# A change to a kernel

A Trainium2 kernel in raw Bass. Each change is traced through the code before it is run; then its result is given, and at the end why.

## The inputs

From the reference program:

~~~python
D_MODEL = 2048
BATCH = 1
SEQ = 256
DEPTH = 1
MEM_LEN = 256
CHUNK = 64
EPS = 1e-6
GLA_HEADS = 4
GLA_DK = D_MODEL // 16
GLA_DV = D_MODEL // 8
GLA_QK = GLA_HEADS * GLA_DK
GLA_V = GLA_HEADS * GLA_DV
GLA_RANK = 16
GLA_TAU = 16.0
GDN_HEADS = 8
GDN_DK = D_MODEL // 16
GDN_DV = D_MODEL // 16
GDN_QK = GDN_HEADS * GDN_DK
GDN_V = GDN_HEADS * GDN_DV
CONV_W = 4
XA_HEADS = 4
XA_DH = D_MODEL // 8
XA_W = XA_HEADS * XA_DH
N_BRANCH = 3
D_FF = ((8 * D_MODEL // 3 + 255) // 256) * 256
IN_SIZES = (GLA_QK, GLA_QK, GLA_V, GLA_RANK, GLA_V,
            2 * GDN_QK + GDN_V, GDN_HEADS, GDN_HEADS, GDN_V,
            XA_W, N_BRANCH * D_MODEL)
W_IN_COLS = sum(IN_SIZES)
kernel_name = "hybrid_gla_gdn_memxattn_macaron"
_drawn_inputs = setup_inputs
def setup_inputs(seed: int = 0) -> dict:
    key = jax.random.key(seed)
    ks = iter(list(jax.random.split(key, 40)))
    L = DEPTH
    def dense(shape, fan_in):
        return jax.random.normal(next(ks), shape, jnp.float32) * (fan_in ** -0.5)
    def gain(n):
        return 1.0 + 0.02 * jax.random.normal(next(ks), (L, n), jnp.float32)
    x = jax.random.normal(next(ks), (BATCH, SEQ, D_MODEL), jnp.float32)
    mem = jax.random.normal(next(ks), (BATCH, MEM_LEN, D_MODEL), jnp.float32)
    dt = jnp.exp(jax.random.uniform(next(ks), (L, GDN_HEADS), jnp.float32,
                                    jnp.log(1e-3), jnp.log(1e-1)))
    gdn_dt_bias = dt + jnp.log(-jnp.expm1(-dt))
    gdn_a_log = jnp.log(jax.random.uniform(next(ks), (L, GDN_HEADS), jnp.float32, 1.0, 16.0))
    return {
        "x": x,
        "mem": mem,
        "n_ffn1_pre": gain(D_MODEL),
        "w_ffn1_gu": dense((L, D_MODEL, 2 * D_FF), D_MODEL),
        "w_ffn1_down": dense((L, D_FF, D_MODEL), D_FF),
        "n_ffn1_post": gain(D_MODEL),
        "n_mix_pre": gain(D_MODEL),
        "w_in": dense((L, D_MODEL, W_IN_COLS), D_MODEL),
        "gla_w_lr2": dense((L, GLA_RANK, GLA_QK), GLA_RANK),
        "gla_b_lr": 0.1 * jax.random.normal(next(ks), (L, GLA_QK), jnp.float32),
        "gla_norm": gain(GLA_DV),
        "gdn_conv": dense((L, CONV_W, 2 * GDN_QK + GDN_V), CONV_W),
        "gdn_a_log": gdn_a_log,
        "gdn_dt_bias": gdn_dt_bias,
        "gdn_norm": gain(GDN_DV),
        "mem_norm": gain(D_MODEL),
        "w_mem_kv": dense((L, D_MODEL, 2 * XA_W), D_MODEL),
        "w_up_gla": dense((L, GLA_V, D_MODEL), GLA_V),
        "w_up_gdn": dense((L, GDN_V, D_MODEL), GDN_V),
        "w_up_xa": dense((L, XA_W, D_MODEL), XA_W),
        "w_out": dense((L, D_MODEL, D_MODEL), D_MODEL),
        "n_mix_post": gain(D_MODEL),
        "n_ffn2_pre": gain(D_MODEL),
        "w_ffn2_gu": dense((L, D_MODEL, 2 * D_FF), D_MODEL),
        "w_ffn2_down": dense((L, D_FF, D_MODEL), D_FF),
        "n_ffn2_post": gain(D_MODEL),
    }
def setup_inputs(seed=0):
    import zlib
    import numpy as np
    out = dict(_drawn_inputs(seed))
    spreads = {}
    factors = {'n_ffn1_pre': 2.868,
     'n_ffn1_post': 4.085,
     'gla_norm': 132.684,
     'gdn_norm': 132.445,
     'mem_norm': 29.717,
     'n_mix_post': 3.944,
     'n_ffn2_pre': 18.825,
     'n_ffn2_post': 93.76,
     'gla_b_lr': 2.807}
    for name, (base, spread) in spreads.items():
        noise = np.random.default_rng([zlib.crc32(name.encode()), seed]).standard_normal(out[name].shape)
        drawn = base * np.exp(spread * noise) if base else spread * noise
        out[name] = __import__('jax').numpy.asarray(drawn.astype(out[name].dtype))
    for name, factor in factors.items():
        out[name] = (out[name] * factor).astype(out[name].dtype)
    return out
~~~

## The kernel

This version passes the check below. Parts that the changes do not touch are left out, as marked.

~~~python
import math
import concourse.bass as bass
from concourse import mybir
from contextlib import ExitStack
D = 2048
SEQ = 256
P = 128
NT = SEQ // P
D_FF = ((8 * D // 3 + 255) // 256) * 256
CW = 512
UK = 2
RING = 4
LOOK = RING
EPS = 1e-6
GLA_H, GLA_DK, GLA_DV = 4, D // 16, D // 8
GLA_TAU = 16.0
GDN_H, GDN_D = 8, D // 16
XA_H, XA_D = 4, D // 8
GLA_QK, GLA_V, RANK = GLA_H * GLA_DK, GLA_H * GLA_DV, 16
GDN_W = GDN_H * GDN_D
XA_W = XA_H * XA_D
TAPS = 4
NEG = -1e30
IN_GQ = 0
IN_GK = IN_GQ + GLA_QK
IN_GV = IN_GK + GLA_QK
IN_LR = IN_GV + GLA_V
IN_GR = IN_LR + RANK
IN_DQ = IN_GR + GLA_V
IN_DK = IN_DQ + GDN_W
IN_DV = IN_DK + GDN_W
IN_B = IN_DV + GDN_W
IN_A = IN_B + GDN_H
IN_DZ = IN_A + GDN_H
IN_XQ = IN_DZ + GDN_W
IN_GATE = IN_XQ + XA_W
KT_D = D // P
KT_F = D_FF // P
KT_O = GLA_V // P
U_D, U_F, U_O = KT_D // UK, KT_F // UK, KT_O // UK
N_GU = D_FF // CW
NG = 4
PHASES = [("gu1", N_GU * 2 * U_D), ("down1", 4 * U_F), ("mem", 4 * U_D), ("proj", NG * 4 * U_D),
          ("gates0", 6 * U_D), ("up0", 6 * U_O), ("gates1", 6 * U_D), ("up1", 6 * U_O),
          ("out", 4 * U_D), ("gu2", N_GU * 2 * U_D), ("down2", 4 * U_F)]
CHUNKS = {"gu1": 2 * N_GU, "down1": 4, "mem": 4, "proj": 4 * NG, "gates0": 6, "up0": 6, "gates1": 6,
          "up1": 6, "out": 4, "gu2": 2 * N_GU, "down2": 4}
UB, QB = {}, {}
# ... lines 49 to 53 left out
N_UNITS = _u
STEP_AT = ([0, 1, None, 2, 3, 4, 5, None] + list(range(6, 26)) + [None, 26, None] + 32 * [None])
TAKE_AT = [U_D - 1, 2 * U_D - 1, STEP_AT.index(22) + 2, 4 * U_D - 1, 5 * U_D - 1, 6 * U_D - 1]
T_X, T_ACT1, T_MEM, T_U, T_M, T_H2, T_ACT2 = 0, 4, 15, 19, 23, 27, 31
R_X, R_MEM, R_D1, R_H1, R_OUT, R_H2, R_D2 = range(7)
LOADED = 48
NORMS = [(R_X, None), (R_MEM, None), (R_D1, None), (R_H1, None), (R_OUT, 0), (R_OUT, 1), (R_H2, None), (R_D2, 0), (R_D2, 1)]
SKEW = RING
SPLIT_SMALL = 20
ONCE = {"act_once": ("wsm_hi", "small_T_ready", "small_out", "tanh_b", "lrT_ready", "softplus", "exp_g", "exp_rest"),
        "pe_once": ("small_done", "small_rows", "lrT_done", "gsum_done"),
        "dve_once": ("wsm_lo", "beta", "a_bias", "softplus_sum", "logdecay", "g_out", "g_rest", "neg_beta")}
LOG_SCALE = -0.5 * math.log(GDN_D)
def hybrid_layer(nc, a, out, h_dram, mk_dram, mv_dram):
# ... lines 68 to 70 left out
    ALU = mybir.AluOpType
    ACT = mybir.ActivationFunctionType
    AXX = mybir.AxisListType.X
    ds = bass.ds
    with ExitStack() as ctx:
        def sb(name, shape, dt=fp32):
            return ctx.enter_context(nc.sbuf_tensor(name, shape, dt))
        def overlay(*groups):
            made = {}
            most, size = 0, {fp32: 4, f32r: 4}
            for group in groups:
                total = 0
                with ExitStack() as c:
                    for name, shape, dt in group:
                        made[name] = c.enter_context(nc.sbuf_tensor(name, shape, dt))
# ... lines 86 to 93 left out
        def sem(name):
            if name not in sems:
                sems[name] = ctx.enter_context(nc.semaphore(name))
            return sems[name]
        def once(name):
            for of, names in ONCE.items():
                if name in names:
                    return sem(of), names.index(name) + 1
# ... lines 102 to 136 left out
        ov = overlay(
            [("nat", [P, NT, D], fp32), ("res", [P, 2, NT, CW], fp32)],
            [("pr", [P, 4, NT, CW], fp32), ("yr", [P, 10, SEQ], fp32)],
            [("gates", [P, 6, NT, CW], fp32)])
        nat, res, pr, yr, gates = (ov[k] for k in ("nat", "res", "pr", "yr", "gates"))
        conv = yr[:, 0:6, :]
        rn = yr[:, 6:10, :].rearrange("p a b -> p (a b)")
# ... lines 144 to 152 left out
        def halves(v, l, h):
            return v.rearrange("p u (b h m) -> p u b h m", h=2, m=1 << l)[:, :, :, h, :]
# ... lines 155 to 159 left out
        masks = sb("masks", [P, 8, P])
        ident = masks[:, 0, :]
        ones = sb("ones", [P, P])
        tri = sb("tri", [P, P])
# ... lines 164 to 192 left out
        acc = ctx.enter_context(nc.psum_tensor("acc", [P, 2, NT, CW], fp32))
        mix = ctx.enter_context(nc.psum_tensor("mix", [P, 4, CW], fp32))
        def m4(b):
            return mix[:, b, :].rearrange("p (u n) -> p u n", n=P)
        def m2(b):
            return mix[:, b, :].rearrange("p (u n) -> p u n", n=SEQ)
        def units(w):
            return w.rearrange("(u k p) n -> u p k n", k=UK, p=P)
        w_gu = [units(a["w_ffn1_gu"][0]), units(a["w_ffn2_gu"][0])]
        w_dn = [units(a["w_ffn1_down"][0]), units(a["w_ffn2_down"][0])]
        w_in, w_kv, w_o = units(a["w_in"][0]), units(a["w_mem_kv"][0]), units(a["w_out"][0])
        w_up = [units(a[k][0]) for k in ("w_up_gla", "w_up_gdn", "w_up_xa")]
        tok = lambda v: v.rearrange("(t p) n -> p t n", p=P)
        x_v, mem_v, out_v = tok(a["x"][0]), tok(a["mem"][0]), tok(out[0])
        h_v = tok(h_dram)
        mk_v = mk_dram.rearrange("(k p) m -> p k m", p=P)
        mv_v = tok(mv_dram)
        hi_ready, lo_ready, unit_used = sem("hi_ready"), sem("lo_ready"), sem("unit_used")
        raw_full = [sem(f"raw_full{s}") for s in range(RING)]
        acc_out = [sem("acc_out0"), sem("acc_out1")]
        t_done, t_hi, t_lo = sem("t_done"), sem("t_hi"), sem("t_lo")
        def half_tiles(count):
            return 2 * count
        def at(base, i, per, j):
            return base + i * per + j
        def norm_at(k, t=None):
            return NORMS.index((k, t)) + 1
        def groups_done(eng, count):
            for name in ("gdn_lo", "gla_lo", "xa_lo"):
                eng.wait_ge(sem(name), count + 1)
        block = ctx.enter_context(nc.Block())
        @block.sync
        def _(sp):
            def load(n, j, pieces):
                s = j % RING
                if not isinstance(n, int) or n >= RING:
                    sp.wait_ge(lo_ready, n - RING + 1)
                col, left = 0, LOADED
                for src in pieces:
                    w = src.shape[-1]
                    inc = left if src is pieces[-1] else 16
                    left -= inc
                    sp.dma_start(raw[:, s, :, col:col + w], src).then_inc(raw_full[s], inc)
                    col += w
            def load_gu(f):
                def step(i):
                    for j in range(2 * U_D):
                        load(at(UB[f"gu{f + 1}"], i, 2 * U_D, j), j,
                             [w_gu[f][j % U_D][:, :, ds(i * CW + j // U_D * D_FF, CW)]])
                step(0)
                with sp.Fori(1, N_GU) as i:
                    step(i)
            def load_down(f):
                with sp.Fori(0, 2) as i:
                    for j in range(2 * U_F):
                        load(at(UB[f"down{f + 1}"], i, 2 * U_F, j), j,
                             [w_dn[f][j % U_F][:, :, ds(i * (2 * CW) + j // U_F * CW, CW)]])
            def load_gates(p):
                with sp.Fori(0, 2) as i:
                    for j in range(3 * U_D):
                        load(at(UB[f"gates{p}"], i, 3 * U_D, j), j,
                             [w_in[j % U_D][:, :, ds(i * CW + (IN_GATE + j // U_D * D + 2 * p * CW), CW)]])
            def load_up(p):
                with sp.Fori(0, 2) as i:
                    for j in range(3 * U_O):
                        load(at(UB[f"up{p}"], i, 3 * U_O, j), j,
                             [w_up[j // U_O][j % U_O][:, :, ds(i * CW + 2 * p * CW, CW)]])
            sp.dma_start(vec[0:KT_D, :], a["n_ffn1_pre"].rearrange("o (k p) -> (o k) p", p=P)).then_inc(sem("gain_in"), 16)
            load_gu(0)
            load_down(0)
            with sp.Fori(0, 2) as i:
                for j in range(2 * U_D):
                    load(at(UB["mem"], i, 2 * U_D, j), j, [w_kv[j % U_D][:, :, ds(i * CW + j // U_D * XA_W, CW)]])
            with sp.Fori(0, NG) as g:
                for j in range(4 * U_D):
                    cols = [[(IN_DQ, 256), (IN_DK, 256)], [(IN_DV, 256), (IN_DZ, 256)],
                            [(IN_GQ, 128), (IN_GK, 128), (IN_GV, 256)], [(IN_GR, 256), (IN_XQ, 256)]][j // U_D]
                    load(at(UB["proj"], g, 4 * U_D, j), j,
                         [w_in[j % U_D][:, :, ds(g * w + o, w)] for o, w in cols])
            load_gates(0)
            load_up(0)
            load_gates(1)
            load_up(1)
            with sp.Fori(0, 4) as i:
                for j in range(U_D):
                    load(at(UB["out"], i, U_D, j), j, [w_o[j][:, :, ds(i * CW, CW)]])
            load_gu(1)
            load_down(1)
            for t in range(NT):
                for c in range(4):
                    if t == 0:
                        sp.wait_ge(sem("h_first"), 4 + c + 1)
                    else:
                        sp.wait_ge(sem("h_ready"), 8 + c + 1)
                    sp.dma_start(out_v[:, t, c * CW:(c + 1) * CW], nat[:, t, c * CW:(c + 1) * CW]).then_inc(sem("out_stored"), 16)
            sp.wait_ge(sem("out_stored"), 8 * 16)
        @block.gpsimd
        def _(pl):
            made = [0]
            def const(ins):
                ins.then_inc(sem("consts"), 1)
                made[0] += 1
                pl.wait_ge(sem("consts"), made[0])
            def select(t, op, fill, base, pattern, mult):
                const(pl.affine_select(out=t, in_=t, compare_op=op, fill=fill, base=base,
                                       pattern=pattern, channel_multiplier=mult))
            const(pl.memset(ident, 0.0))
            select(ident, ALU.not_equal, 1.0, 0, [[-1, P]], 1)
            const(pl.memset(halfn[:, :], -0.5))
            const(pl.memset(cst[:, 0:1], EPS))
# ... lines 303 to 332 left out
            for dst, src in ((gnorm[:, :], a["gla_norm"].broadcast_to([P, GLA_DV])),
# ... lines 334 to 336 left out
                pl.dma_start(dst, src).then_inc(sem("small_in"), 16)
            def rsqrt(k, half=False, t=None):
                n = norm_at(k, t)
                ts = slice(0, NT) if t is None else slice(t, t + 1)
                pl.wait_ge(sem("norm_sum"), n)
                f = 4.0 if half else 1.0
                pl.tensor_scalar(rsw[:, k, ts], ssum[:, k, ts], f / D, f * EPS, ALU.mult, ALU.add).then_inc(sem("norm_mean"), 1)
                pl.wait_ge(sem("norm_mean"), n)
                pl.tensor_tensor(rs[:, k, ts], rsw[:, k, ts], halfn[:, ts], ALU.pow).then_inc(sem("norm_rs"), 1)
            def store_h(b, c):
                pl.wait_ge(sem("h_ready"), 4 * b + c + 1)
                pl.dma_start(h_v[:, :, c * CW:(c + 1) * CW], nat[:, :, c * CW:(c + 1) * CW]).then_inc(sem("h_stored"), 16)
            def fetch(c):
                if c == 0:
                    pl.wait_ge(unit_used, UB["mem"])
                if c >= 2:
                    pl.wait_ge(sem("h_ready"), c - 1)
                pl.dma_start(res[:, c % 2], x_v[:, :, c * CW:(c + 1) * CW]).then_inc(sem(f"res_in{c % 2}"), 16)
                pl.dma_start(post_a[:, c % 2], a["n_ffn1_post"][:, c * CW:(c + 1) * CW].broadcast_to([P, CW])).then_inc(sem(f"res_in{c % 2}"), 16)
            def fetch_block(b, post):
                pl.dma_start(block_post[b][:, :], post.broadcast_to([P, D])).then_inc(sem("post_in"), 16)
                pl.wait_ge(sem("h_stored"), 4 * b * 16)
                pl.dma_start(block_res[b][:, :, :], h_v).then_inc(sem("h_in"), 16)
# ... lines 360 to 387 left out
            with pl.Fori(0, NG) as g:
                groups_done(pl, g)
                pl.dma_start(mkh[:, :, :], mk_v[:, ds(g * 2, 2), :]).then_inc(sem("mkv_in"), 16)
                pl.dma_start(mvh[:, :, :], mv_v[:, :, ds(g * 256, 256)]).then_inc(sem("mkv_in"), 16)
                pl.dma_start(lr2g[:, :], a["gla_w_lr2"][0][:, ds(g * P, P)]).then_inc(sem("mkv_in"), 16)
                pl.memset(att[:, :, :, :], 0.0).then_inc(sem("att_zero"), 1)
                pl.wait_ge(sem("group_consts"), g * 3 + 3)
# ... lines 395 to 423 left out
        def _(pe):
# ... lines 425 to 437 left out
            def chunk(n0, j0, count, hi, lo, par, before, between=None, skip=0, skew=0):
                for j in range(skip, count - skew):
                    unit(n0 + j, j0 + j, hi, lo, UK * j, par, j == 0, j == count - 1, before)
                    if between is not None:
                        between(j0 + j)
# ... lines 443 to 479 left out
            def transposed(tq, src, pair, free=0):
                if not isinstance(tq, int) or tq - free > 0:
                    pe.wait_ge(t_lo, half_tiles(tq - free))
                v = mix[:, 2 * pair:2 * pair + 2, :].rearrange("p b (k s) -> p (b k) s", s=SEQ)
                for blk in range(4):
                    for t in range(NT):
                        ins = nc.tensor.transpose(v[:, blk, t * P:(t + 1) * P], src[:, t, blk * P:(blk + 1) * P], ident)
                ins.then_inc(t_done, 1)
            def gu(f, i, first):
                base, q = UB[f"gu{f + 1}"], QB[f"gu{f + 1}"] // 2
                def between(j):
                    if j == 2 and not first:
                        pe.wait_ge(acc_out[1], q + i)
                        transposed((T_ACT1, T_ACT2)[f] - 1 + i, nat[:, :, CW:2 * CW], 0)
                    if first and j < U_D - 1:
                        pe.wait_ge(t_lo, half_tiles((T_X, T_H2)[f]) + j + 2)
                    if first and f == 0 and j == U_D:
                        pe.wait_ge(sem("vecs_in"), 5 * 16)
                        nc.tensor.transpose(mix[:, 3, 0:4 * KT_D + 4], vec[:, :], ident[0:4 * KT_D + 4, 0:4 * KT_D + 4])
                        nc.tensor.transpose(mix[:, 3, P:P + TAPS * 24], convn[:, :],
                                            ident[0:TAPS * 24, 0:TAPS * 24]).then_inc(sem("vecT_done"), 1)
                if first:
                    front(f, q)
                    pe.wait_ge(t_lo, half_tiles((T_X, T_H2)[f]) + SKEW + 1)
                for half in range(2):
                    chunk(at(base, i, 2 * U_D, half * U_D), half * U_D, U_D, x_hi, x_lo, half, q + i, between,
                          skip=SKEW if first and half == 0 else 0)
            def first_rows(f, c):
                if f == 0:
                    pe.wait_ge(sem(f"x_in{c}"), 16)
                else:
                    pe.wait_ge(sem("h_first"), c + 1)
                v = mix[:, 2 * c:2 * c + 2, :].rearrange("p b (k s) -> p (b k) s", s=SEQ)
                for blk in range(4):
                    ins = nc.tensor.transpose(v[:, blk, 0:P], nat[:, 0, c * CW + blk * P:c * CW + (blk + 1) * P], ident)
                ins.then_inc(sem("first_done"), 1)
            def second_rows(f, c):
                if f == 0:
                    pe.wait_ge(sem(f"x_in{4 + c}"), 16)
                else:
                    pe.wait_ge(sem("h_ready"), 4 + c + 1)
                v = mix[:, 2 * c:2 * c + 2, :].rearrange("p b (k s) -> p (b k) s", s=SEQ)
                for blk in range(4):
                    ins = nc.tensor.transpose(v[:, blk, P:2 * P], nat[:, 1, c * CW + blk * P:c * CW + (blk + 1) * P], ident)
                ins.then_inc(t_done, 1)
            def norm_chunk(f, c):
                if f == 0:
                    pe.wait_ge(sem(f"x_in{c}"), 16)
                else:
                    pe.wait_ge(sem("h_ready"), 4 + c + 1)
                transposed((T_X, T_H2)[f] + c, nat[:, :, c * CW:(c + 1) * CW], c % 2, min(c, 1))
            def down(f):
                base, q = UB[f"down{f + 1}"], QB[f"down{f + 1}"] // 2
                def between(j):
                    if j == 2 and i == 0:
                        pe.wait_ge(acc_out[1], q)
                        transposed((T_ACT1, T_ACT2)[f] + N_GU - 1, nat[:, :, CW:2 * CW], 0)
                    if f == 0 and i == 0 and j in (3, 8, 13, 18):
                        c = (j - 3) // 5
                        pe.wait_ge(sem(f"mem_in{c % 2}"), 16 * (c // 2 + 1))
                        transposed(T_MEM + c, res[:, c % 2], c % 2)
                    if i == 0 and j == U_F - 3:
                        pe.wait_ge(t_lo, half_tiles((T_ACT1, T_ACT2)[f] + N_GU))
# ... lines 543 to 593 left out
            def mixer_steps(slot, g):
# ... lines 595 to 640 left out
                if j == 6:
                    need("vb_ready")
                    for h in range(2):
                        for t in range(NT):
# ... lines 645 to 647 left out
                            nc.tensor.matmul(m4(0)[:, u, :], kt, qt, start=True, stop=True)
                            ins = nc.tensor.transpose(m4(1)[:, u, :], kt, ident)
                    ins.then_inc(sem("kk_done"), 1)
                    need("prob_ready")
                    for mt in range(2):
                        for t in range(NT):
                            ins = nc.tensor.transpose(m2(3)[:, mt, t * P:(t + 1) * P], prob[:, t, mt * P:(mt + 1) * P], ident)
                    ins.then_inc(sem("xa_pT"), 1)
                if j == 7:
                    need("l_ready")
                    for u in range(4):
                        ins = nc.tensor.transpose(m4(0)[:, u, :], lmat[:, u, :], ident)
                    ins.then_inc(sem("ux_done"), 1)
                    need("probT_ready")
# ... lines 662 to 666 left out
                for l in range(1, 7):
                    if j == 6 + 2 * l:
                        need("xt_ready", g * 6 + l)
                        need("lleft_ready", g * 6 + l)
                        for h in range(2):
                            two = slice(2 * h, 2 * h + 2)
                            nc.tensor.matmul(m4(0)[:, h, :], lleft[l - 1][:, h * P:(h + 1) * P], halves(xinv[:, two, :], l, 1),
                                             start=True, stop=True)
                            ins = nc.tensor.transpose(m4(2)[:, h, :], xleft[:, h, :], ident)
                        ins.then_inc(sem("ux_done"), 1)
                    if j == 7 + 2 * l:
# ... lines 678 to 684 left out
                if j == 9:
                    need("xa_lo", g + 2)
                    pe.wait_ge(acc_out[0], qp + g * 2 + 2)
                    for b in range(2):
                        for t in range(NT):
                            ins = nc.tensor.transpose(m2(3)[:, b, t * P:(t + 1) * P], pr[:, 2, t, b * P:(b + 1) * P], ident)
                    ins.then_inc(sem("gla_in"), 1)
                if j == 10:
                    need("gqk_ready")
                    nc.tensor.matmul(mix[:, 3, 0:SEQ], lr2g[:, :], lrT[:, :], start=True, stop=True).then_inc(sem("gla_lr"), 1)
                for n in range(4):
                    if j == 13 + 2 * n:
# ... lines 697 to 699 left out
                        for li in range(2):
                            for t in range(NT):
                                cols = slice(t * P, (t + 1) * P)
                                k_, q_ = (ge[:, li, cols], gq[:, li, cols]) if n or li else (gqk[:, 1, cols], gqk[:, 0, cols])
                                ins = nc.tensor.matmul(m4(3)[:, 2 * li + t, :], k_, q_, start=True, stop=True)
# ... lines 705 to 720 left out
                if j == 22:
# ... lines 722 to 724 left out
                    nc.tensor.matmul(m2(3)[:, 0, :], att[:, 0, 0, :], v[:, 0], start=True, stop=True)
                    nc.tensor.matmul(m2(3)[:, 1, :], att[:, 0, 1, :], v[:, 1], start=True, stop=False)
                    nc.tensor.matmul(m2(3)[:, 1, :], attx, v[:, 0], start=False, stop=True).then_inc(sem("gla_o"), 1)
                if j == 22:
                    need("wT_ready")
                    need("state_ready")
                    for h in range(2):
                        nc.tensor.matmul(m4(0)[:, h, :], xinv[:, 2 * h + 1, :], vb[:, 2 * h + 1, :], start=True, stop=False)
                        ins = nc.tensor.matmul(m4(0)[:, h, :], wTn[:, h, :], state[:, h, :], start=False, stop=True)
                    ins.then_inc(sem("gdn_v1"), 1)
                if j == 23:
                    need("vn_ready", g * 2 + 2)
                    for h in range(2):
                        nc.tensor.matmul(m4(2)[:, 2 * h, :], attnT[:, 2 * h, :], vnew[:, 2 * h, :], start=True, stop=True)
                        nc.tensor.matmul(m4(2)[:, 2 * h + 1, :], attnT[:, 2 * h + 1, :], vnew[:, 2 * h + 1, :], start=True, stop=False)
                        ins = nc.tensor.matmul(m4(2)[:, 2 * h + 1, :], qe[:, h, :], state[:, h, :], start=False, stop=True)
                    ins.then_inc(sem("gdn_o"), 1)
                if j == 26:
                    need("ggo_ready")
                    for b in range(2):
                        for t in range(NT):
                            ins = nc.tensor.transpose(m2(3)[:, b, t * P:(t + 1) * P], ggo[:, t, b * P:(b + 1) * P], ident)
                    ins.then_inc(sem("gla_oT"), 1)
                if j == 26:
                    need("og_ready")
                    for h in range(2):
                        for t in range(NT):
                            ins = nc.tensor.transpose(m2(0)[:, h, t * P:(t + 1) * P], og[:, 2 * h + t, :], ident)
                    ins.then_inc(sem("gdn_oT"), 1)
            def group(g, mixed):
                for c in range(4):
                    chunk(at(UB["proj"], g, 4 * U_D, c * U_D), c * U_D, U_D, u_hi, u_lo, c % 2,
                          QB["proj"] // 2 + g * 2 + c // 2, (lambda j: mixer_steps(j, mixed)) if mixed is not None else small_steps)
            def gate_logits(p, mixed):
                for k in range(6):
                    chunk(at(UB[f"gates{p}"], 0, 0, k * U_D), k * U_D, U_D, u_hi, u_lo, k % 2, QB[f"gates{p}"] // 2 + k // 2,
                          (lambda j: mixer_steps(j, mixed)) if mixed is not None else
                          (lambda j: mixture(2 * p - 1) if j == 1 else None))
            def mixture(n):
                pe.wait_ge(sem("m_ready"), n + 1)
                transposed(T_M + n, msum[:, :, :], 0)
            def up(p):
                groups_done(pe, NG)
                for n2 in range(2):
                    for br in range(3):
                        k = 3 * n2 + br
                        chunk(UB[f"up{p}"] + k * U_O, k * U_O, U_O, o_hi[:, br], o_lo[:, br], k % 2,
                              QB[f"up{p}"] // 2 + k // 2, lambda j: mixture(2 * p) if j == 13 else None)
            def output():
                def between(j):
                    if j == 1:
                        mixture(3)
                    if j == 5:
                        pe.wait_ge(t_lo, half_tiles(T_M + 4))
                pe.wait_ge(t_lo, half_tiles(T_M + 3))
                for c in range(4):
                    chunk(UB["out"] + c * U_D, c * U_D, U_D, x_hi, x_lo, c % 2, QB["out"] // 2 + c // 2, between,
                          skew=SKEW if c == 3 else 0)
                back(UB["out"] + 3 * U_D, 3 * U_D, U_D, x_hi, x_lo, 1, lambda j: first_rows(1, j - 2) if j >= 2 else None)
            pe.wait_ge(sem("first_consts"), 1)
            pe.wait_ge(sem("gain_in"), 16)
            nc.tensor.transpose(mix[:, 3, 0:KT_D], vec[0:KT_D, :], ident[0:KT_D, 0:KT_D]).then_inc(sem("vecT_done"), 1)
            first_rows(0, 0)
            pe.wait_ge(sem("vecT_ready"), 1)
            first_rows(0, 1)
            gu(0, 0, True)
            with pe.Fori(1, N_GU) as i:
                gu(0, i, False)
            down(0)
            memory()
            pe.wait_ge(t_lo, half_tiles(T_U + 4))
            pe.wait_ge(sem("all_consts"), 1)
            group(0, None)
            with pe.Fori(1, NG) as g:
                group(g, g - 1)
            gate_logits(0, NG - 1)
            up(0)
            gate_logits(1, None)
            up(1)
            output()
            gu(1, 0, True)
            with pe.Fori(1, N_GU) as i:
                gu(1, i, False)
            down(1)
        @block.scalar
        def _(ac):
            act = nc.scalar.activation
            def split(n, per_i, j):
                s = j % RING
                i, n0, per = per_i
                load_count = (n0 + LOOK) // RING + j // RING
                ac.wait_ge(raw_full[s], i * (per // RING * LOADED) + LOADED * (load_count + 1))
                ac.wait_ge(unit_used, n + 1)
                act(whi[:, s], raw[:, s], ACT.Copy).then_inc(hi_ready, 1)
            def slots(n0, i, per, tasks, until=None):
                for j in range(per):
                    if until is None or j + LOOK < until:
                        split(at(n0, i, per, j), (i, n0, per), j)
                    tasks(j)
            def squares(k, c, src):
                for t in range(NT):
                    n = 8 * k + 2 * c + t
                    if n:
                        ac.wait_ge(sem("squared"), n)
                    act(junk[:, :], src[:, t, :], ACT.Square, accum_out=ssp[:, k, t, c:c + 1]).then_inc(sem("squared"), 1)
            def square_rows(n, b, t):
                k = (None, R_OUT, R_D2)[b]
                if t == 0:
                    ac.wait_ge(sem("first_half"), b)
                else:
                    ac.wait_ge(unit_used, n + 1)
                ac.wait_ge(sem("squared"), 8 * k + 6 + t)
                act(junk[:, :], acc[:, 1, t, :], ACT.Square, accum_out=ssp[:, k, t, 3:4]).then_inc(sem("squared"), 1)
            def square_product(n, par, b, c):
                k = (None, R_OUT, R_D2)[b]
                ac.wait_ge(unit_used, n + 1)
                for t in range(NT):
                    ac.wait_ge(sem("squared"), 8 * k + 2 * c + t)
                    if t == 1:
                        ac.wait_ge(sem("taken"), 8 * (b - 1) + 2 * c + 1)
                    act(junk[:, :], acc[:, par, t, :], ACT.Square, accum_out=ssp[:, k, t, c:c + 1]).then_inc(sem("squared"), 1)
            def upper_rows(f, c, t):
                v = mix[:, 2 * c:2 * c + 2, :].rearrange("p b (k s) -> p (b k) s", s=SEQ)
                rows, gain = slice(t * P, (t + 1) * P), (0, 3 * KT_D)[f] + 4 * c
                if t == 0:
                    ac.wait_ge(sem("first_done"), 2 * f + c + 1)
                else:
                    ac.wait_ge(t_done, (T_X, T_H2)[f] + c + 1)
                for half in range(2):
                    for blk in (2 * half, 2 * half + 1):
                        ins = act(x_hi[:, 4 * c + blk, rows], v[:, blk, rows], ACT.Copy, scale=vecT[:, gain + blk:gain + blk + 1])
                    ins.then_inc(sem("first_hi") if t == 0 else t_hi, 1)
            def upper(tq, dst, pair, gain=None, scale=1.0):
                v = mix[:, 2 * pair:2 * pair + 2, :].rearrange("p b (k s) -> p (b k) s", s=SEQ)
                ac.wait_ge(t_done, tq + 1)
                if gain is None:
                    act(dst, v, ACT.Copy, scale=scale).then_inc(t_hi, 2)
                else:
                    for half in range(2):
                        for blk in (2 * half, 2 * half + 1):
                            ins = act(dst[:, blk, :], v[:, blk, :], ACT.Copy, scale=vecT[:, gain + blk:gain + blk + 1])
                        ins.then_inc(t_hi, 1)
            def take_out(n, par, dst, k):
                ac.wait_ge(unit_used, n + 1)
                for t in range(NT):
                    ins = act(dst[:, t, :], acc[:, par, t, :], ACT.Copy, scale=rs[:, k, t:t + 1])
                ins.then_inc(acc_out[par], 1)
            def gu(f, i, first):
                n0, q = UB[f"gu{f + 1}"], QB[f"gu{f + 1}"] // 2
                def tasks(j):
                    if first and j in (1, 3):
                        first_upper(f, 2 + j // 2)
                    if first and 3 <= j < 7:
                        c = j - 3
                        squares((R_X, R_H2)[f], c, nat[:, :, c * CW:(c + 1) * CW])
                    if first and f == 0 and j == U_D:
                        ac.wait_ge(sem("vecT_done"), 2)
                        act(vecT[:, KT_D:], mix[:, 3, KT_D:4 * KT_D + 4], ACT.Copy).then_inc(sem("vecT_ready"), 1)
                        act(convT[:, :, :, :].rearrange("p a b c -> p (a b c)"), mix[:, 3, P:P + TAPS * 24],
                            ACT.Copy).then_inc(sem("vecT_ready"), 1)
                        ac.wait_ge(sem("vecT_ready"), 3)
                    if j == 2 and not first:
                        upper((T_ACT1, T_ACT2)[f] - 1 + i, act_hi[:, ds(i * 4 - 4, 4), :], 0)
                    if j == U_D - 1:
                        if first:
                            ac.wait_ge(sem("norm_rs"), norm_at((R_X, R_H2)[f]))
                            ac.wait_ge(t_lo, half_tiles((T_X, T_H2)[f] + 4))
                            if f == 1:
                                ac.wait_ge(sem("h_stored"), 8 * 16)
                        ac.wait_ge(unit_used, at(n0, i, 2 * U_D, j) + 1)
                        if not first:
                            ac.wait_ge(acc_out[1], q + i)
                        for t in range(NT):
                            ins = act(nat[:, t, 0:CW], acc[:, 0, t, :], ACT.Silu, scale=rs[:, (R_X, R_H2)[f], t:t + 1])
                        ins.then_inc(acc_out[0], 1)
                slots(n0, i, 2 * U_D, tasks)
            def first_upper(f, c):
                upper((T_X, T_H2)[f] + c, x_hi[:, 4 * c:4 * c + 4, :], c % 2, (0, 3 * KT_D)[f] + 4 * c)
            def down(f):
                n0, q = UB[f"down{f + 1}"], QB[f"down{f + 1}"] // 2
                def tasks(j):
# ... lines 906 to 912 left out
                    if j % U_F == U_F - 1:
                        par = j // U_F
                        c = 2 * i + par
                        if f == 0:
                            ac.wait_ge(acc_out[par], q + i + 1)
                            squares(R_D1, c, nat[:, :, c * CW:(c + 1) * CW])
                        elif c < 3:
                            square_product(at(n0, i, 2 * U_F, j), par, 2, c)
# ... lines 921 to 925 left out
            def memory():
                def tasks(j):
# ... lines 928 to 931 left out
                    if j in (4, 6, 8, 10):
                        c = (j - 4) // 2
                        squares(R_H1, c, nat[:, :, c * CW:(c + 1) * CW])
                    if j == SPLIT_SMALL:
                        ac.wait_ge(sem("small_in"), 4 * 16)
# ... lines 937 to 954 left out
            def st_step(ins):
                ins.then_inc(sem("st_act"), 1)
                stc[0] += 1
                ac.wait_ge(sem("st_act"), stc[0])
# ... lines 959 to 983 left out
            def mixer_steps(slot, g):
# ... lines 985 to 1036 left out
                if j == 7:
                    need("xa_o")
                    act(o_hi[:, 2, ds(g * 2, 2), :], m2(3), ACT.Copy).then_inc(sem("xa_hi"), 1)
                if j == 9:
                    need("gla_in")
# ... lines 1042 to 1090 left out
                if j == 26:
                    need("gla_oT")
                    act(o_hi[:, 0, ds(g * 2, 2), :], m2(3), ACT.Copy).then_inc(sem("gla_hi"), 1)
                if j == 26:
                    need("gdn_oT")
                    act(o_hi[:, 1, ds(g * 2, 2), :], m2(0), ACT.Copy).then_inc(sem("gdn_hi"), 1)
            def free_chunk(c, mixed):
                if c < 4:
                    for name in (("gdn_in",), ("gdn_in", "silu_zr"), ("gla_in", "gla_o"), ("xa_in", "silu_zr"))[c]:
                        ac.wait_ge(sem(name), mixed + 1)
                else:
                    groups_done(ac, mixed + 1)
# ... lines 1103 to 1113 left out
                        elif mixed is not None:
                            free_chunk(c, mixed)
                        take_out(at(UB["proj"], g, 4 * U_D, (c + 1) * U_D - 1), c % 2, pr[:, c], R_H1)
                slots(UB["proj"], g, 4 * U_D, tasks)
            def gate_logits(p, mixed):
                def tasks(j):
                    if mixed is not None:
                        mixer_steps(j, mixed)
                    elif j == 1:
                        mixture(2 * p - 1)
                    if j in TAKE_AT:
                        k = TAKE_AT.index(j)
                        if mixed is not None:
                            free_chunk(k, mixed)
                        elif k == 0:
                            ac.wait_ge(sem("m_ready"), 2 * p)
                        take_out(UB[f"gates{p}"] + (k + 1) * U_D - 1, k % 2, gates[:, k], R_H1)
                slots(UB[f"gates{p}"], 0, 6 * U_D, tasks)
            def mixture(n):
                upper(T_M + n, x_hi[:, 4 * n:4 * n + 4, :], 0, scale=0.5)
            def up(p):
                def tasks(j):
                    if j % U_O == 0:
                        k = j // U_O
                        if k == 0:
                            ac.wait_ge(acc_out[1], QB[f"gates{p}"] // 2 + 3)
                        act(gates[:, k], gates[:, k], ACT.Tanh, scale=0.5).then_inc(sem("gate_ready"), 1)
                    if j == 13:
                        mixture(2 * p)
                slots(UB[f"up{p}"], 0, 6 * U_O, tasks)
            def output():
                def tasks(j):
                    if j == 1:
                        mixture(3)
                    if j % U_D == U_D - 1 and j < 3 * U_D:
                        c = j // U_D
                        square_product(UB["out"] + j, c % 2, 1, c)
                    if j == 4 * U_D - SKEW - 1:
                        square_rows(None, 1, 0)
                    if j == 4 * U_D - 3:
                        upper_rows(1, 0, 0)
                        square_rows(UB["out"] + 4 * U_D - 1, 1, 1)
                    if j == 4 * U_D - 2:
                        upper_rows(1, 1, 0)
                slots(UB["out"], 0, 4 * U_D, tasks)
            for t in range(NT):
                for c in range(2):
                    ac.dma_start(nat[:, t, c * CW:(c + 1) * CW], x_v[:, t, c * CW:(c + 1) * CW]).then_inc(sem(f"x_in{4 * t + c}"), 16)
            for c in (2, 3):
                ac.dma_start(nat[:, :, c * CW:(c + 1) * CW], x_v[:, :, c * CW:(c + 1) * CW]).then_inc(sem(f"x_in{c}"), 16)
            ac.wait_ge(sem("first_consts"), 1)
            act(bias_c[:, :], cst[:, 0:1], ACT.Copy)
            ac.wait_ge(sem("vecT_done"), 1)
            act(vecT[:, 0:KT_D], mix[:, 3, 0:KT_D], ACT.Copy).then_inc(sem("vecT_ready"), 1)
            ac.wait_ge(sem("vecT_ready"), 1)
            for s in range(RING):
                if s % 2 == 0:
                    upper_rows(0, s // 2, 0)
                ac.wait_ge(raw_full[s], LOADED)
                act(whi[:, s], raw[:, s], ACT.Copy).then_inc(hi_ready, 1)
            upper_rows(0, 0, 1)
            upper_rows(0, 1, 1)
            gu(0, 0, True)
            with ac.Fori(1, N_GU) as i:
                gu(0, i, False)
            down(0)
            memory()
            group(0, None)
            with ac.Fori(1, NG) as g:
                group(g, g - 1)
            gate_logits(0, NG - 1)
            up(0)
            gate_logits(1, None)
            up(1)
            output()
            upper_rows(1, 0, 1)
            upper_rows(1, 1, 1)
            gu(1, 0, True)
            with ac.Fori(1, N_GU) as i:
                gu(1, i, False)
            down(1)
        @block.vector
        def _(ve):
            tt, stt, ts = nc.vector.tensor_tensor, nc.vector.scalar_tensor_tensor, nc.vector.tensor_scalar
            def split(n, j):
                s = j % RING
                ve.wait_ge(hi_ready, n + LOOK + 1)
                tt(wlo[:, s], raw[:, s], whi[:, s].bitcast(fp32), ALU.subtract).then_inc(lo_ready, 1)
            def slots(n0, i, per, tasks, until=None):
                for j in range(per):
                    tasks(j)
                    if until is None or j + LOOK < until:
                        split(at(n0, i, per, j), j)
            def lower(tq, dst, dst_hi, pair, gain=None, scale=None):
                v = mix[:, 2 * pair:2 * pair + 2, :].rearrange("p b (k s) -> p (b k) s", s=SEQ)
# ... lines 1209 to 1223 left out
            def first_lower(f, c):
                rows = slice(4 * c, 4 * c + 4)
                lower((T_X, T_H2)[f] + c, x_lo[:, rows, :], x_hi[:, rows, :], c % 2, (0, 3 * KT_D)[f] + 4 * c)
            def lower_rows(f, c, t):
                v = mix[:, 2 * c:2 * c + 2, :].rearrange("p b (k s) -> p (b k) s", s=SEQ)
                rows, gain = slice(t * P, (t + 1) * P), (0, 3 * KT_D)[f] + 4 * c
                for half in range(2):
                    if t == 0:
                        ve.wait_ge(sem("first_hi"), 4 * f + 2 * c + half + 1)
                    else:
                        ve.wait_ge(t_hi, half_tiles((T_X, T_H2)[f] + c) + half + 1)
                    for blk in (2 * half, 2 * half + 1):
                        ins = stt(x_lo[:, 4 * c + blk, rows], v[:, blk, rows], vecT[:, gain + blk:gain + blk + 1],
                                  x_hi[:, 4 * c + blk, rows].bitcast(fp32), ALU.mult, ALU.subtract)
                    ins.then_inc(sem("first_lo") if t == 0 else t_lo, 1)
            def norm_sum(k, t=None):
                ts = slice(0, NT) if t is None else slice(t, t + 1)
                ve.wait_ge(sem("squared"), 8 * k + 8 - (t == 0))
                nc.vector.tensor_reduce(ssum[:, k, ts], ssp[:, k, ts], AXX, ALU.add).then_inc(sem("norm_sum"), 1)
            def residual_rows(b, t, c):
                k, cs = (None, R_OUT, R_D2)[b], slice(c * CW, (c + 1) * CW)
                if c == 0:
                    ve.wait_ge(sem("norm_rs"), norm_at(k, t))
                    ve.wait_ge(sem("h_in"), 16 * b)
                    ve.wait_ge(sem("taken"), 8 * b - 1 + t)
                ins = stt(nat[:, t, cs], nat[:, t, cs], rs[:, k, t:t + 1], block_res[b][:, t, cs], ALU.mult, ALU.add)
                ins.then_inc(sem("h_first" if t == 0 else "h_ready"), 1)
            def residual(b, k, c):
                if c == 0:
                    ve.wait_ge(sem("norm_rs"), norm_at(k))
                cs = slice(c * CW, (c + 1) * CW)
                ve.wait_ge(sem(f"res_in{c % 2}"), 32 * (c // 2 + 1))
                for t in range(NT):
                    ins = stt(nat[:, t, cs], nat[:, t, cs], rs[:, k, t:t + 1], post_a[:, c % 2], ALU.mult, ALU.mult)
                ins.then_inc(sem("normed"), 1)
                ve.wait_ge(sem("normed"), c + 1)
                tt(nat[:, :, cs], nat[:, :, cs], res[:, c % 2], ALU.add).then_inc(sem("h_ready"), 1)
            def gu(f, i, first):
                n0, q = UB[f"gu{f + 1}"], QB[f"gu{f + 1}"] // 2
                k = (R_X, R_H2)[f]
                def tasks(j):
                    if first and j == 1:
                        first_lower(f, 2)
                    if first and j == 4:
                        first_lower(f, 3)
                    if first and j == 6:
                        norm_sum(k)
                    if j == 2 and not first:
                        rows = ds(i * 4 - 4, 4)
                        lower((T_ACT1, T_ACT2)[f] - 1 + i, act_lo[:, rows, :], act_hi[:, rows, :], 0)
                    if j == 2 * U_D - 1:
                        if first:
                            ve.wait_ge(sem("norm_rs"), norm_at(k))
                        ve.wait_ge(unit_used, at(n0, i, 2 * U_D, j) + 1)
                        ve.wait_ge(acc_out[0], q + i + 1)
                        ve.wait_ge(t_done, (T_ACT1, T_ACT2)[f] + i)
                        for t in range(NT):
                            ins = stt(nat[:, t, CW:2 * CW], acc[:, 1, t, :], rs[:, k, t:t + 1], nat[:, t, 0:CW], ALU.mult, ALU.mult)
                        ins.then_inc(acc_out[1], 1)
                slots(n0, i, 2 * U_D, tasks)
            def take_rows(n, b, t):
                k, cs = (None, R_OUT, R_D2)[b], slice(3 * CW, 4 * CW)
                if t == 0:
                    ve.wait_ge(sem("first_half"), b)
                else:
                    ve.wait_ge(unit_used, n + 1)
                ve.wait_ge(sem("squared"), 8 * k + 6 + t + 1)
                tt(nat[:, t, cs], acc[:, 1, t, :], block_post[b][:, cs], ALU.mult).then_inc(sem("taken"), 1)
                if t == 1:
                    ve.wait_ge(sem("taken"), 8 * b)
                    nc.vector.engine_nop().then_inc(acc_out[1], 1)
            def take_product(n, par, b, c):
                ve.wait_ge(unit_used, n + 1)
                cs = slice(c * CW, (c + 1) * CW)
                if b == 0:
                    nc.vector.tensor_copy(nat[:, :, cs], acc[:, par]).then_inc(acc_out[par], 1)
                    return
                if c == 0:
                    ve.wait_ge(sem("post_in"), 16 * b)
                tt(nat[:, 1, cs], acc[:, par, 1, :], block_post[b][:, cs], ALU.mult).then_inc(sem("taken"), 1)
                ve.wait_ge(sem("squared"), 8 * (None, R_OUT, R_D2)[b] + 2 * c + 1)
                tt(nat[:, 0, cs], acc[:, par, 0, :], block_post[b][:, cs], ALU.mult).then_inc(sem("taken"), 1)
                ve.wait_ge(sem("taken"), 8 * (b - 1) + 2 * c + 2)
                ve.wait_ge(sem("squared"), 8 * (None, R_OUT, R_D2)[b] + 2 * c + 2)
# ... lines 1308 to 1362 left out
            def mixer_steps(slot, g):
# ... lines 1364 to 1367 left out
                def conv_taps(b):
                    need("conv_seed", g * 3 + b + 1)
                    for s in range(1, TAPS):
                        if s > 1:
                            need("conv_tap", g * 6 + 2 * b + s - 1)
                        for h in range(2):
                            y = conv[:, 2 * b + h, s:SEQ]
                            ins = stt(y, mix[:, b, h * SEQ:(h + 1) * SEQ - s], cwg[:, 3 * (TAPS - 1 - s) + b, h:h + 1], y,
                                      ALU.mult, ALU.add)
                        ins.then_inc(sem("conv_tap" if s < TAPS - 1 else "conv_done"), 1)
                if j == 0:
                    groups_done(ve, g)
                    nc.vector.tensor_copy(gs[:, :, :], st[:, :, :, ds(g * 2, 2)].rearrange("p a t h -> p (a t) h")).then_inc(sem("group_consts"), 1)
                    nc.vector.tensor_copy(cwg[:, :, :], convT[:, :, :, ds(g * 2, 2)].rearrange("p a b h -> p (a b) h")).then_inc(sem("group_consts"), 1)
                    nc.vector.tensor_copy(blr[:, :], vecT[:, ds(g + 4 * KT_D, 1)]).then_inc(sem("group_consts"), 1)
                    conv_taps(0)
                if j == 1:
# ... lines 1385 to 1433 left out
                def left(l):
                    need("x_ready", g * 7 + l)
                    nc.vector.tensor_copy(xleft.rearrange("p h (t b m) -> p (h t) b m", t=NT, m=1 << l),
                                          halves(xinv, l, 0)).then_inc(sem("xt_ready"), 1)
                for l in range(7):
                    if l == 0 and j == 7:
                        need("ux_done", g * 7 + 1)
                        tt(zb[:, :, :], m4(0), lev[:, 0, :].unsqueeze(1).broadcast_to([P, 4, P]), ALU.mult).then_inc(sem("z_ready"), 1)
                        need("z_ready", g * 7 + 1)
                        tt(xinv, ident.unsqueeze(1).broadcast_to([P, 4, P]), zb[:, :, :], ALU.subtract).then_inc(sem("x_ready"), 1)
                        left(1)
                    if l and j == 6 + 2 * l:
# ... lines 1446 to 1455 left out
                if j == 8:
                    need("xa_hi")
                    tt(o_lo[:, 2, ds(g * 2, 2), :], m2(3), o_hi[:, 2, ds(g * 2, 2), :].bitcast(fp32), ALU.subtract).then_inc(sem("xa_lo"), 1)
                if j == 10:
                    need("lsl", g * 2 + 1)
# ... lines 1461 to 1520 left out
                if j == 26:
                    need("gla_hi")
                    tt(o_lo[:, 0, ds(g * 2, 2), :], m2(3), o_hi[:, 0, ds(g * 2, 2), :].bitcast(fp32), ALU.subtract).then_inc(sem("gla_lo"), 1)
                if j == 26:
                    need("gdn_hi")
                    tt(o_lo[:, 1, ds(g * 2, 2), :], m2(0), o_hi[:, 1, ds(g * 2, 2), :].bitcast(fp32), ALU.subtract).then_inc(sem("gdn_lo"), 1)
            def group(g, mixed):
                slots(UB["proj"], g, 4 * U_D, small_steps if mixed is None else (lambda j: mixer_steps(j, mixed)))
            def gate_logits(p, mixed):
                slots(UB[f"gates{p}"], 0, 6 * U_D, (lambda j: mixer_steps(j, mixed)) if mixed is not None else
                      (lambda j: mixture(2 * p - 1) if j == 1 else None))
            def mixture(n):
                rows = slice(4 * n, 4 * n + 4)
                lower(T_M + n, x_lo[:, rows, :], x_hi[:, rows, :], 0, scale=0.5)
            def up(p):
                def tasks(j):
                    if j % U_O == U_O - 1:
# ... lines 1538 to 1541 left out
                        if br == 0:
                            ve.wait_ge(t_done, T_M + n)
                            stt(msum[:, :, :], gates[:, k], 1.0, acc[:, k % 2], ALU.add, ALU.mult).then_inc(acc_out[k % 2], 1)
                        else:
                            stt(mtmp[:, :, :], gates[:, k], 1.0, acc[:, k % 2], ALU.add, ALU.mult).then_inc(acc_out[k % 2], 1)
                            ve.wait_ge(acc_out[k % 2], QB[f"up{p}"] // 2 + k // 2 + 1)
                            ve.wait_ge(acc_out[(k - 1) % 2], QB[f"up{p}"] // 2 + (k - 1) // 2 + 1)
# ... lines 1549 to 1610 left out
_INS = ["x", "mem", "n_ffn1_pre", "w_ffn1_gu", "w_ffn1_down", "n_ffn1_post", "n_mix_pre", "w_in", "gla_w_lr2",
# ... lines 1612 to 1614 left out
def kernel(**inputs):
# ... lines 1616 to 1622 left out
    for name in _INS:
        arr = _np.ascontiguousarray(inputs[name])
        arrays[name] = arr
        aps[name] = nc.dram_tensor(name, arr.shape, _mybir.dt.from_np(arr.dtype), kind="ExternalInput").ap()
    out = nc.dram_tensor("out", (1, SEQ, D), f32, kind="ExternalOutput").ap()
    h = nc.dram_tensor("h_scratch", (SEQ, D), f32, kind="Internal").ap()
    mk = nc.dram_tensor("mk_scratch", (XA_W, SEQ), f32, kind="Internal").ap()
    mv = nc.dram_tensor("mv_scratch", (SEQ, XA_W), f32, kind="Internal").ap()
# ... lines 1631 to 1634 left out
~~~

## The check

Each version is built for the chip and then run in the instruction-level simulator with its race detector on. The run must end, and the outputs must be finite and agree with the reference within bounds. A version can fail by a data race, a semaphore race, a deadlock, NaN or inf, wrong values, a read of memory that it has not written, or a refusal by the build. The simulator fills memory that was never written with NaN and refuses most reads of bytes that still belong to an earlier tile.

## Change 1, to the kernel above

~~~diff
--- before.py
+++ after.py
@@ -235,11 +235,19 @@
                     sp.dma_start(raw[:, s, :, col:col + w], src).then_inc(raw_full[s], inc)
                     col += w
             def load_gu(f):
-                def step(i):
+                def step(i, f=1):
                     for j in range(2 * U_D):
                         load(at(UB[f"gu{f + 1}"], i, 2 * U_D, j), j,
-                             [w_gu[f][j % U_D][:, :, ds(i * CW + j // U_D * D_FF, CW)]])
-                step(0)
+                             [w_gu[w][j % U_D][:, :, ds(i * CW + j // U_D * D_FF, CW)]])
+                        if f == 0 and j in (1, 3):
+                            for c in range(2):
+                                if j == 1:
+                                    sp.dma_start(nat[:, 1, c * CW:(c + 1) * CW], x_v[:, 1, c * CW:(c + 1) * CW]).then_inc(sem(f"x_in{4 + c}"), 16)
+                                else:
+                                    cs = slice((2 + c) * CW, (3 + c) * CW)
+                                    sp.dma_start(nat[:, :, cs], x_v[:, :, cs]).then_inc(sem(f"x_in{2 + c}"), 16)
+                w = f
+                step(0, f)
                 with sp.Fori(1, N_GU) as i:
                     step(i)
             def load_down(f):
@@ -787,6 +795,8 @@
             first_rows(0, 0)
             pe.wait_ge(sem("vecT_ready"), 1)
             first_rows(0, 1)
+            for _ in range(10):
+                nc.tensor.transpose(acc[:, 1, 0, 0:P], ident, ident)
             gu(0, 0, True)
             with pe.Fori(1, N_GU) as i:
                 gu(0, i, False)
@@ -1156,11 +1166,8 @@
                     if j == 4 * U_D - 2:
                         upper_rows(1, 1, 0)
                 slots(UB["out"], 0, 4 * U_D, tasks)
-            for t in range(NT):
-                for c in range(2):
-                    ac.dma_start(nat[:, t, c * CW:(c + 1) * CW], x_v[:, t, c * CW:(c + 1) * CW]).then_inc(sem(f"x_in{4 * t + c}"), 16)
-            for c in (2, 3):
-                ac.dma_start(nat[:, :, c * CW:(c + 1) * CW], x_v[:, :, c * CW:(c + 1) * CW]).then_inc(sem(f"x_in{c}"), 16)
+            for c in range(2):
+                ac.dma_start(nat[:, 0, c * CW:(c + 1) * CW], x_v[:, 0, c * CW:(c + 1) * CW]).then_inc(sem(f"x_in{c}"), 16)
             ac.wait_ge(sem("first_consts"), 1)
             act(bias_c[:, :], cst[:, 0:1], ACT.Copy)
             ac.wait_ge(sem("vecT_done"), 1)
~~~

### Trace

1. Hunks in order.
   - Sync block, `load_gu`: `step(i)` becomes `step(i, f=1)`, so `f` inside it is now a parameter. The weights are indexed by `w_gu[w]`, with `w = f` set before the calls. The first call is `step(0, f)` and the loop calls `step(i)`. Four x loads into `nat` are added under `f == 0 and j in (1, 3)`, on `x_in4`, `x_in5`, `x_in2` and `x_in3`.
   - Tensor block: ten transposes of `ident` into `acc[:, 1, 0, 0:P]` before `gu(0, 0, True)`.
   - Scalar block: six x loads become two, `nat[:, 0, ...]` for c = 0 and 1 on `x_in0` and `x_in1`.

2. Names in the first hunk. `w` is assigned after `def step` but before `step(0, f)` is called, so the closure finds it. In `load_gu(0)` w = 0 and in `load_gu(1)` w = 1, so the weight tensor is always the intended one. The parameter `f` is 0 only in `load_gu(0)`'s `step(0, f)`. In the Fori calls it takes its default, 1, in both `load_gu(0)` and `load_gu(1)`. Uses of `f` in the body: `UB[f"gu{f + 1}"]`, and the test for the x loads. For the latter the default keeps x from being reloaded in the loop, since `f == 0` is false there.

3. The base in that loop. `load(at(UB[f"gu{f + 1}"], i, 2 * U_D, j), j, ...)` now reads `UB["gu2"]` in `load_gu(0)`'s Fori. What does the unit number do? In `load`: `if not isinstance(n, int) or n >= RING: sp.wait_ge(lo_ready, n - RING + 1)`. It does not select the slot, which is `s = j % RING`; it only sets the wait.

4. Numbers. D_FF = 5632, so KT_F = 44, U_F = 22, N_GU = 11. KT_D = 16 and U_D = 8; KT_O = 8 and U_O = 4. Phase sizes before gu2: gu1 11·2·8 = 176, down1 88, mem 32, proj 128, gates0 48, up0 24, gates1 48, up1 24, out 32. Their sum is 600. The lines filling `UB` are left out; the printed uses (`UB["out"] + 3 * U_D`, `wait_ge(unit_used, UB["mem"])`, `N_UNITS = _u`) treat it as a running first-unit number, and gu1 must start at 0 for the first loads to pass `n >= RING`.

5. First trip, `step(0, 0)`: n = j from 0 to 15. For j = 0 to 3 no wait. For j = 4 the wait is lo_ready >= 1, for j = 15 it is lo_ready >= 12. The Vector engine adds one per split (`tt(wlo[:, s], ...).then_inc(lo_ready, 1)`), so these can be met as in a normal ring. Sixteen units get loaded.

6. Second trip, Fori i = 1, j = 0: n = 600 + 16 + 0 = 616, and the wait is lo_ready >= 613. The expected value for unit 16 would be 13. Can lo_ready reach 613 with only 16 units in the ring? Each lo_ready increment by the printed `split` follows `ve.wait_ge(hi_ready, n + LOOK + 1)`. Each hi_ready increment follows `ac.wait_ge(raw_full[s], ...)`. After 16 loads each `raw_full[s]` stands at 4·48 = 192. The Scalar split in gu(0, 0) at j = 12 has load_count = (0 + 4)//4 + 3 = 4 and needs raw_full[0] >= 48·5 = 240. That fifth load of slot 0 is the very load that sync is holding. So the Scalar engine stops at that split at the latest, and hi_ready reaches at most 16 (four from the preamble and twelve from the loop).

7. The Vector side: its split at n = 12 waits for hi_ready >= 17, so it stops there too. Its loop adds twelve (n = 0 to 11). The printed lines show the prologue Scalar splits of units 0 to 3 but not their Vector counterparts, which lie in left-out code; no more than one per loaded unit fits, so lo_ready is about 16 at most, far short of 613. Sync waits for Vector, Vector for Scalar, and Scalar for sync's next load. The cycle is closed. Does any other queue supply `raw_full`? The only printed `then_inc(raw_full[s], inc)` is in `load` on sync, and sync is an in-order stream standing at the wait.

8. Does the exact value of `UB["gu2"]` matter? Anything above UB["gu1"] + 3 exceeds what sixteen loaded units could give at this point, since the wait would be at least 17 with base 4. With gu1 alone taking 176 units the base is at least 176, so the finding does not rest on the omitted lines' details. The same default in `load_gu(1)` gives `UB["gu2"]`, which is right, but it is never reached.

9. The moved x loads. They are issued in `step(0, 0)` after the load of j = 1 and of j = 3, where sync has no waits because n < RING. `x_in4` and `x_in5` get 16 each, on rows of t = 1, columns c = 0 and 1; `x_in2` and `x_in3` get 16 each for both t. These are the same destinations and counts that Scalar issued before, and each semaphore still has a single transfer. Readers: `second_rows` waits for `x_in{4 + c}` at 16, `norm_chunk` for `x_in{c}` at 16. The Scalar `squares` of chunk 0 and 1 come after `upper_rows(0, c, 1)` waited for `t_done`, and chunk 2 and 3 come after `first_upper` for j = 1 and 3. So no reader depended on Scalar having issued the loads. DMAs from sync and scalar share the 16 engines, as the Trainium skill states under "Issuing engines are not separate DMA queues", so only timing moves.

10. The ten transposes. `ident` was made ready by `pe.wait_ge(sem("first_consts"), 1)` ahead of the earlier transposes. Output `acc[:, 1, 0, 0:P]` is fp32 PSUM, 512 bytes in one bank, and input and output have the same dtype. Does anything read that bank at the time? Printed Scalar and Vector readers of `acc` wait for `unit_used`, `acc_out` or `first_half`, none of which these transposes raise. They repeat writes on one engine, and the Trainium skill says that matmuls start and complete in program order, so later units on the same bank follow them. What `front` and `unit` do with flags is left out; the half-1 chunk begins with a first-unit flag `j == 0`, and leftover data would matter only if it did not clear. The loop variable `_` is local to the function and harms nothing.

11. Ranking. The default argument's wrong base stalls sync at its first load of the second gu1 step, on every schedule, before any output is formed. Nothing found in the added loads or transposes fails earlier: all of step 0's semaphores can be met and no new pair of accesses lacks an order. The forecast is a hang: sync waiting for lo_ready near 613 while at most about 16 can arrive.

Verdict before the run: it deadlocks (chance of passing: 2 in 100).

### Result

The version deadlocked.

~~~text
DeadlockException: Deadlock detected!
simulate(): machine quiescent with 8 timeline(s) still parked — deadlock:
  Core 0: DVE waits for ACT, ACT waits for SP, SP waits for DVE.
  The program has branches, so an instruction said to be still to come may never run.
  Core 0: DVE is stuck at I-12852 (TensorTensor, kernel.py:1208): hi_ready (Sem100) is 16 and must be >= 17. ACT I-10431 (Activation, kernel.py:828) would add 1, but comes 1 instruction after I-10430, where ACT is stuck; 495 more instructions would add to it.
  Core 0: ACT is stuck at I-10430 (EventSemaphore, just before kernel.py:828): raw_full0 (Sem103) is 192 and must be >= 240. SP I-99 (DMACopy, kernel.py:235) would add 48, but comes 1 instruction after I-14836, where SP is stuck; 75 more instructions would add to it.
  Core 0: SP is stuck at I-14836 (FusedRegOps, just before kernel.py:235): lo_ready (Sem101) is 16 and must be >= 613. DVE I-12852 (TensorTensor, kernel.py:1208) would add 1, but DVE is stuck at it; 495 more instructions would add to it.
  Core 0: PL is stuck at I-2482 (EventSemaphore, just before kernel.py:373): t_done (Sem109) is 4 and must be >= 16. PE I-2960 (Matmult, kernel.py:494) would add 1, but comes 47 instructions after I-2904, where PE is stuck; 19 more instructions would add to it.
  Core 0: PE is stuck at I-2904 (EventSemaphore, just before kernel.py:442): lo_ready (Sem101) is 16 and must be >= 17. DVE I-12852 (TensorTensor, kernel.py:1208) would add 1, but DVE is stuck at it; 495 mo
~~~

## Trying a fix

Steps 3 and 6 found it: the message has SP stuck with lo_ready 16 against 613, which is 600 + 16 - 4 + 1, the wait of unit 616. The default `f=1` of `step` gives the loop of `load_gu(0)` the base `UB["gu2"]`. A repair must keep the phase's base in every trip, yet issue the x loads only in the first.

~~~diff
--- before.py
+++ after.py
@@ -236,9 +236,9 @@
                     col += w
             def load_gu(f):
-                def step(i, f=1):
+                def step(i, first=False):
                     for j in range(2 * U_D):
                         load(at(UB[f"gu{f + 1}"], i, 2 * U_D, j), j,
-                             [w_gu[w][j % U_D][:, :, ds(i * CW + j // U_D * D_FF, CW)]])
-                        if f == 0 and j in (1, 3):
+                             [w_gu[f][j % U_D][:, :, ds(i * CW + j // U_D * D_FF, CW)]])
+                        if first and f == 0 and j in (1, 3):
                             for c in range(2):
                                 if j == 1:
@@ -247,6 +247,5 @@
                                     cs = slice((2 + c) * CW, (3 + c) * CW)
                                     sp.dma_start(nat[:, :, cs], x_v[:, :, cs]).then_inc(sem(f"x_in{2 + c}"), 16)
-                w = f
-                step(0, f)
+                step(0, True)
                 with sp.Fori(1, N_GU) as i:
                     step(i)
~~~

With `f` taken from `load_gu`, unit 16 waits for lo_ready >= 13, which the sixteen splits meet, and `first` keeps x from being loaded again over `nat` in the loop. The run now reaches code that the hang hid: the ten transposes into `acc[:, 1, 0, 0:P]`, whose bank is later opened by a chunk with j == 0, and the moved x loads, whose semaphores and counts are unchanged. Both look ordered, so the remaining risk is small. Chance of passing: 90 in 100.

The patched version passed the check.

The pass confirms that the loop's base was the fault: the patch cures it and adds no wait. Nothing of the change is given up; the moved x loads and the ten transposes stay. They passed together with the repair, so neither is proven alone, and the patched version was not run on a chip. The hang had not hidden them, as was said before the run: it left the Tensor engine waiting for lo_ready >= 17, the count that unit 16 needs, with t_done at 4. The transposes stand before `gu(0, 0, True)`, and those four increments follow its waits for the moved x loads, so both had been passed. What the hang hid was the code from the second gu1 step on, and on Scalar and Vector also what follows their waits for the split at j = 12 of the first. `load_down`, printed beside `load_gu`, has no inner parameter that hides `f`, so it needs no such mending.

## Why change 1 failed

The rule comes from the code: a wait must be reachable by increments that do not depend on it. Before the change `step` had no `f` of its own, so each call took the phase from `load_gu`, and the wait asked only for the split four units back. On a chip (not run) the same semaphore waits would hang; the Trainium skill's page on debugging hangs names unsatisfiable waits as a usual cause.

The trace in hindsight. The forecast of a hang was right. Step 6 decided it, and steps 4 and 5 hold with it. Step 7's "about 16 at most" turned out to be exactly 16, which settles the doubt over the Vector prologue left out.

Step 8 also holds: base 4 gives n = 20 and a wait for 17, while base 3 gives a wait for 16, which sixteen units can meet.

Step 4 rested partly on the unseen lines that fill `UB`; the message confirms its sum. Steps 9 and 10 raised no second fault, and the patched version passed with both the moved loads and the ten transposes in it.

To carry over. When a nested function gains a parameter with a default, check whether its name hides an outer variable that the body still uses, and compute the waits for every call that omits the argument.
